# A change to a kernel

A Trainium2 kernel in raw Bass. Each change is traced through the code before it is run; then its result is given, and at the end why.

## The inputs

From the reference program:

~~~python
D_MODEL = 2048
BATCH = 1
SEQ = 256
DEPTH = 1
MEM_LEN = 256
CHUNK = 64
EPS = 1e-6
GLA_HEADS = 4
GLA_DK = D_MODEL // 16
GLA_DV = D_MODEL // 8
GLA_QK = GLA_HEADS * GLA_DK
GLA_V = GLA_HEADS * GLA_DV
GLA_RANK = 16
GLA_TAU = 16.0
GDN_HEADS = 8
GDN_DK = D_MODEL // 16
GDN_DV = D_MODEL // 16
GDN_QK = GDN_HEADS * GDN_DK
GDN_V = GDN_HEADS * GDN_DV
CONV_W = 4
XA_HEADS = 4
XA_DH = D_MODEL // 8
XA_W = XA_HEADS * XA_DH
N_BRANCH = 3
D_FF = ((8 * D_MODEL // 3 + 255) // 256) * 256
IN_SIZES = (GLA_QK, GLA_QK, GLA_V, GLA_RANK, GLA_V,
            2 * GDN_QK + GDN_V, GDN_HEADS, GDN_HEADS, GDN_V,
            XA_W, N_BRANCH * D_MODEL)
W_IN_COLS = sum(IN_SIZES)
kernel_name = "hybrid_gla_gdn_memxattn_macaron"
_drawn_inputs = setup_inputs
def setup_inputs(seed: int = 0) -> dict:
    key = jax.random.key(seed)
    ks = iter(list(jax.random.split(key, 40)))
    L = DEPTH
    def dense(shape, fan_in):
        return jax.random.normal(next(ks), shape, jnp.float32) * (fan_in ** -0.5)
    def gain(n):
        return 1.0 + 0.02 * jax.random.normal(next(ks), (L, n), jnp.float32)
    x = jax.random.normal(next(ks), (BATCH, SEQ, D_MODEL), jnp.float32)
    mem = jax.random.normal(next(ks), (BATCH, MEM_LEN, D_MODEL), jnp.float32)
    dt = jnp.exp(jax.random.uniform(next(ks), (L, GDN_HEADS), jnp.float32,
                                    jnp.log(1e-3), jnp.log(1e-1)))
    gdn_dt_bias = dt + jnp.log(-jnp.expm1(-dt))
    gdn_a_log = jnp.log(jax.random.uniform(next(ks), (L, GDN_HEADS), jnp.float32, 1.0, 16.0))
    return {
        "x": x,
        "mem": mem,
        "n_ffn1_pre": gain(D_MODEL),
        "w_ffn1_gu": dense((L, D_MODEL, 2 * D_FF), D_MODEL),
        "w_ffn1_down": dense((L, D_FF, D_MODEL), D_FF),
        "n_ffn1_post": gain(D_MODEL),
        "n_mix_pre": gain(D_MODEL),
        "w_in": dense((L, D_MODEL, W_IN_COLS), D_MODEL),
        "gla_w_lr2": dense((L, GLA_RANK, GLA_QK), GLA_RANK),
        "gla_b_lr": 0.1 * jax.random.normal(next(ks), (L, GLA_QK), jnp.float32),
        "gla_norm": gain(GLA_DV),
        "gdn_conv": dense((L, CONV_W, 2 * GDN_QK + GDN_V), CONV_W),
        "gdn_a_log": gdn_a_log,
        "gdn_dt_bias": gdn_dt_bias,
        "gdn_norm": gain(GDN_DV),
        "mem_norm": gain(D_MODEL),
        "w_mem_kv": dense((L, D_MODEL, 2 * XA_W), D_MODEL),
        "w_up_gla": dense((L, GLA_V, D_MODEL), GLA_V),
        "w_up_gdn": dense((L, GDN_V, D_MODEL), GDN_V),
        "w_up_xa": dense((L, XA_W, D_MODEL), XA_W),
        "w_out": dense((L, D_MODEL, D_MODEL), D_MODEL),
        "n_mix_post": gain(D_MODEL),
        "n_ffn2_pre": gain(D_MODEL),
        "w_ffn2_gu": dense((L, D_MODEL, 2 * D_FF), D_MODEL),
        "w_ffn2_down": dense((L, D_FF, D_MODEL), D_FF),
        "n_ffn2_post": gain(D_MODEL),
    }
def setup_inputs(seed=0):
    import zlib
    import numpy as np
    out = dict(_drawn_inputs(seed))
    spreads = {}
    factors = {'n_ffn1_pre': 2.868,
     'n_ffn1_post': 4.085,
     'gla_norm': 132.684,
     'gdn_norm': 132.445,
     'mem_norm': 29.717,
     'n_mix_post': 3.944,
     'n_ffn2_pre': 18.825,
     'n_ffn2_post': 93.76,
     'gla_b_lr': 2.807}
    for name, (base, spread) in spreads.items():
        noise = np.random.default_rng([zlib.crc32(name.encode()), seed]).standard_normal(out[name].shape)
        drawn = base * np.exp(spread * noise) if base else spread * noise
        out[name] = __import__('jax').numpy.asarray(drawn.astype(out[name].dtype))
    for name, factor in factors.items():
        out[name] = (out[name] * factor).astype(out[name].dtype)
    return out
~~~

## The kernel

This version passes the check below. Parts that the changes do not touch are left out, as marked.

~~~python
import math
import concourse.bass as bass
from concourse import mybir
from contextlib import ExitStack
D = 2048
SEQ = 256
P = 128
NT = SEQ // P
D_FF = ((8 * D // 3 + 255) // 256) * 256
CW = 512
UK = 2
RING = 4
# ... lines 13 to 21 left out
TAPS = 4
# ... lines 23 to 36 left out
KT_D = D // P
# ... lines 38 to 40 left out
N_GU = D_FF // CW
# ... lines 42 to 47 left out
UB, QB = {}, {}
_u = _q = 0
for _name, _n in PHASES:
    UB[_name], QB[_name] = _u, _q
# ... lines 52 to 60 stand in the diff
SKEW = RING
SPLIT_SMALL = 20
# ... lines 63 to 66 left out
def hybrid_layer(nc, a, out, h_dram, mk_dram, mv_dram):
# ... lines 68 to 74 left out
    with ExitStack() as ctx:
# ... lines 76 to 93 left out
        def sem(name):
            if name not in sems:
                sems[name] = ctx.enter_context(nc.semaphore(name))
            return sems[name]
        def once(name):
            for of, names in ONCE.items():
                if name in names:
                    return sem(of), names.index(name) + 1
# ... lines 102 to 104 left out
        ov = overlay(
            [("act_hi", [P, KT_F, SEQ], f32r), ("act_lo", [P, KT_F, SEQ], f32r)],
            [("u_hi", [P, KT_D, SEQ], f32r), ("u_lo", [P, KT_D, SEQ], f32r),
             ("o_hi", [P, 3, KT_O, SEQ], f32r), ("o_lo", [P, 3, KT_O, SEQ], f32r),
             ("msum", [P, NT, CW], fp32), ("mtmp", [P, NT, CW], fp32)],
# ... lines 110 to 119 stand in the diff
        res_mix, post_mix = ov["res_mix"], ov["post_mix"]
# ... lines 121 to 126 stand in the diff
             ("xqT", [P, 2, SEQ], fp32), ("ge", [P, 2, SEQ], fp32), ("gq", [P, 2, SEQ], fp32),
             ("att", [P, 2, NT, P], fp32), ("rg", [P, NT, 256], fp32),
# ... lines 129 to 134 stand in the diff
        att, rg, mkh, mvh = (ov[k] for k in ("att", "rg", "mkh", "mvh"))
        attx = cb[:, 0, :]
        ov = overlay(
            [("nat", [P, NT, D], fp32), ("res", [P, 2, NT, CW], fp32)],
            [("pr", [P, 4, NT, CW], fp32), ("yr", [P, 10, SEQ], fp32)],
            [("gates", [P, 6, NT, CW], fp32)])
        nat, res, pr, yr, gates = (ov[k] for k in ("nat", "res", "pr", "yr", "gates"))
        turned, swapped = nat[:, 0, D // 2:D], nat[:, 1, D // 2:D]
# ... lines 143 to 168 left out
        vecT = sb("vecT", [P, 4 * KT_D + 4])
# ... lines 170 to 210 left out
        hi_ready, lo_ready, unit_used = sem("hi_ready"), sem("lo_ready"), sem("unit_used")
        raw_full = [sem(f"raw_full{s}") for s in range(RING)]
        acc_out = [sem("acc_out0"), sem("acc_out1")]
        t_done, t_hi, t_lo = sem("t_done"), sem("t_hi"), sem("t_lo")
        def half_tiles(count):
            return 2 * count
        def at(base, i, per, j):
# ... lines 218 to 231 stand in the diff
        block = ctx.enter_context(nc.Block())
        @block.sync
        def _(sp):
            def load(n, j, pieces):
# ... lines 236 to 239 left out
                for src in pieces:
# ... lines 241 to 243 left out
                    sp.dma_start(raw[:, s, :, col:col + w], src).then_inc(raw_full[s], inc)
# ... lines 245 to 294 left out
                        sp.wait_ge(sem("h_ready"), 8 + c + 1)
# ... lines 296 to 298 left out
        def _(pl):
# ... lines 300 to 313 left out
            rows = lambda v: v.rearrange("o (k p) -> (o k) p", p=P)
# ... lines 315 to 325 left out
            for l in range(7):
                m = 1 << l
                upper = lev[:, l, :].rearrange("p (b h m) -> p b h m", h=2, m=m)[:, :, 1, :]
# ... lines 329 to 346 left out
            def rsqrt(k, half=False, t=None):
# ... lines 348 to 351 left out
                pl.tensor_scalar(rsw[:, k, ts], ssum[:, k, ts], f / D, f * EPS, ALU.mult, ALU.add).then_inc(sem("norm_mean"), 1)
                pl.wait_ge(sem("norm_mean"), n)
                pl.tensor_tensor(rs[:, k, ts], rsw[:, k, ts], halfn[:, ts], ALU.pow).then_inc(sem("norm_rs"), 1)
            def store_h(b, c):
                pl.wait_ge(sem("h_ready"), 4 * b + c + 1)
                pl.dma_start(h_v[:, :, c * CW:(c + 1) * CW], nat[:, :, c * CW:(c + 1) * CW]).then_inc(sem("h_stored"), 16)
            def fetch(c):
                if c == 0:
                    pl.wait_ge(unit_used, UB["mem"])
                if c >= 2:
                    pl.wait_ge(sem("h_ready"), c - 1)
                pl.dma_start(res[:, c % 2], x_v[:, :, c * CW:(c + 1) * CW]).then_inc(sem(f"res_in{c % 2}"), 16)
                pl.dma_start(post_a[:, c % 2], a["n_ffn1_post"][:, c * CW:(c + 1) * CW].broadcast_to([P, CW])).then_inc(sem(f"res_in{c % 2}"), 16)
            def fetch_block(b, post):
# ... lines 366 to 388 stand in the diff
            pl.wait_ge(unit_used, UB["mem"])
            w_all = a["w_in"][0].rearrange("(k p) n -> p k n", p=P)
            pl.dma_start(wsm[:, :, 0:RANK], w_all[:, :, IN_LR:IN_LR + RANK]).then_inc(sem("wsm_in"), 16)
            pl.dma_start(wsm[:, :, RANK:32], w_all[:, :, IN_B:IN_B + 2 * GDN_H]).then_inc(sem("wsm_in"), 16)
            for i in range(2):
                pl.wait_ge(sem("mk_ready"), i + 1)
                pl.dma_start(mk_v[:, 4 * i:4 * i + 4, :], mkT[:, :, :]).then_inc(sem("mk_stored"), 16)
                pl.wait_ge(acc_out[1], QB["mem"] // 2 + i + 1)
# ... lines 397 to 399 left out
            pl.wait_ge(unit_used, UB["proj"])
            with pl.Fori(0, NG) as g:
# ... lines 402 to 407 left out
                pl.tensor_tensor(zb[:, :, :].rearrange("p (h t) n -> p h t n", t=NT),
                                 tri[:, :].unsqueeze(1).unsqueeze(1).broadcast_to([P, 2, NT, P]),
                                 gs[:, 0:NT, :].rearrange("p t h -> p h t").unsqueeze(3).broadcast_to([P, 2, NT, P]),
                                 ALU.mult).then_inc(sem("grhs_ready"), 1)
                pl.wait_ge(sem("silu_zr"), g + 1)
                zg4 = zg[:, :, :].rearrange("p t (h n) -> p (t h) n", h=2)
                pl.tensor_tensor(zg4, zg4, dnorm[:, :].unsqueeze(1).broadcast_to([P, 4, P]), ALU.mult).then_inc(sem("zg_ready"), 1)
                pl.tensor_tensor(rg[:, :, :], rg[:, :, :], gnorm[:, :].unsqueeze(1).broadcast_to([P, NT, 256]),
                                 ALU.mult).then_inc(sem("rg_ready"), 1)
                pl.wait_ge(sem("l_ready"), g + 1)
                for l in range(1, 7):
                    dst, src = lleft[l - 1].rearrange("p (u b m) -> p u b m", u=4, m=1 << l), halves(lmat, l, 0)
                    if l == 1:
                        one = ones[:, 0:P // 2].rearrange("p (b m) -> p b m", m=1 << l).unsqueeze(1)
# ... lines 422 to 436 stand in the diff
            rsqrt(R_D2, True, 1)
        @block.tensor
        def _(pe):
            def unit(n, j, hi, lo, k0, par, first, last, before):
                s = j % RING
                pe.wait_ge(lo_ready, n + 1)
                if first and (not isinstance(before, int) or before > 0):
                    pe.wait_ge(acc_out[par], before)
# ... lines 445 to 494 left out
            def transposed(tq, src, pair, free=0):
                if not isinstance(tq, int) or tq - free > 0:
                    pe.wait_ge(t_lo, half_tiles(tq - free))
                v = mix[:, 2 * pair:2 * pair + 2, :].rearrange("p b (k s) -> p (b k) s", s=SEQ)
                for blk in range(4):
                    for t in range(NT):
                        ins = nc.tensor.transpose(v[:, blk, t * P:(t + 1) * P], src[:, t, blk * P:(blk + 1) * P], ident)
                ins.then_inc(t_done, 1)
# ... lines 503 to 527 left out
            def second_rows(f, c):
                if f == 0:
                    pe.wait_ge(sem(f"x_in{4 + c}"), 16)
                else:
                    pe.wait_ge(sem("h_ready"), 4 + c + 1)
# ... lines 533 to 535 left out
                ins.then_inc(t_done, 1)
            def norm_chunk(f, c):
                if f == 0:
                    pe.wait_ge(sem(f"x_in{c}"), 16)
                else:
                    pe.wait_ge(sem("h_ready"), 4 + c + 1)
                transposed((T_X, T_H2)[f] + c, nat[:, :, c * CW:(c + 1) * CW], c % 2, min(c, 1))
# ... lines 543 to 552 stand in the diff
                for i in range(2):
                    for half in range(2):
                        last = (f, i, half) == (1, 1, 1)
                        chunk(at(base, i, 2 * U_F, half * U_F), half * U_F, U_F, act_hi, act_lo, half, q + i, between,
                              skew=SKEW if last else 0)
                        if last:
                            back(at(base, i, 2 * U_F, half * U_F), half * U_F, U_F, act_hi, act_lo, half)
            def memory():
# ... lines 561 to 573 stand in the diff
                        for blk in range(4):
# ... lines 575 to 580 stand in the diff
            def small_steps(j):
                if j == 0:
                    pe.wait_ge(*once("wsm_lo"))
                    for k in range(KT_D):
# ... lines 585 to 603 left out
            def mixer_steps(slot, g):
# ... lines 605 to 763 left out
            def group(g, mixed):
                for c in range(4):
                    chunk(at(UB["proj"], g, 4 * U_D, c * U_D), c * U_D, U_D, u_hi, u_lo, c % 2,
                          QB["proj"] // 2 + g * 2 + c // 2, (lambda j: mixer_steps(j, mixed)) if mixed is not None else small_steps)
# ... lines 768 to 792 stand in the diff
                back(UB["out"] + 3 * U_D, 3 * U_D, U_D, x_hi, x_lo, 1, lambda j: first_rows(1, j - 2) if j >= 2 else None)
            pe.wait_ge(sem("first_consts"), 1)
            pe.wait_ge(sem("gain_in"), 16)
            nc.tensor.transpose(mix[:, 3, 0:KT_D], vec[0:KT_D, :], ident[0:KT_D, 0:KT_D]).then_inc(sem("vecT_done"), 1)
# ... lines 797 to 800 left out
            with pe.Fori(1, N_GU) as i:
# ... lines 802 to 808 stand in the diff
                group(g, g - 1)
            gate_logits(0, NG - 1)
            up(0)
# ... lines 812 to 819 left out
        def _(ac):
# ... lines 821 to 833 left out
            def squares(k, c, src):
                for t in range(NT):
                    n = 8 * k + 2 * c + t
                    if n:
                        ac.wait_ge(sem("squared"), n)
                    act(junk[:, :], src[:, t, :], ACT.Square, accum_out=ssp[:, k, t, c:c + 1]).then_inc(sem("squared"), 1)
# ... lines 840 to 855 left out
            def upper_rows(f, c, t):
                v = mix[:, 2 * c:2 * c + 2, :].rearrange("p b (k s) -> p (b k) s", s=SEQ)
                rows, gain = slice(t * P, (t + 1) * P), (0, 3 * KT_D)[f] + 4 * c
# ... lines 859 to 866 left out
            def upper(tq, dst, pair, gain=None, scale=1.0):
                v = mix[:, 2 * pair:2 * pair + 2, :].rearrange("p b (k s) -> p (b k) s", s=SEQ)
                ac.wait_ge(t_done, tq + 1)
                if gain is None:
                    act(dst, v, ACT.Copy, scale=scale).then_inc(t_hi, 2)
                else:
                    for half in range(2):
                        for blk in (2 * half, 2 * half + 1):
                            ins = act(dst[:, blk, :], v[:, blk, :], ACT.Copy, scale=vecT[:, gain + blk:gain + blk + 1])
                        ins.then_inc(t_hi, 1)
            def blocks(v):
                return v.rearrange("p k (t q l) -> p (k t) q l", t=NT, l=32)
# ... lines 879 to 884 stand in the diff
                    ins = act(dst[:, t, :], acc[:, par, t, :], ACT.Copy, scale=rs[:, k, t:t + 1])
                ins.then_inc(acc_out[par], 1)
            def gu(f, i, first):
                n0, q = UB[f"gu{f + 1}"], QB[f"gu{f + 1}"] // 2
                def tasks(j):
# ... lines 890 to 894 left out
                    if first and f == 0 and j == U_D:
                        ac.wait_ge(sem("vecT_done"), 2)
                        act(vecT[:, KT_D:], mix[:, 3, KT_D:4 * KT_D + 4], ACT.Copy).then_inc(sem("vecT_ready"), 1)
                        act(convT[:, :, :, :].rearrange("p a b c -> p (a b c)"), mix[:, 3, P:P + TAPS * 24],
                            ACT.Copy).then_inc(sem("vecT_ready"), 1)
# ... lines 900 to 902 left out
                    if j == U_D - 1:
                        if first:
                            ac.wait_ge(sem("norm_rs"), norm_at((R_X, R_H2)[f]))
                            ac.wait_ge(t_lo, half_tiles((T_X, T_H2)[f] + 4))
                            if f == 1:
                                ac.wait_ge(sem("h_stored"), 8 * 16)
                        ac.wait_ge(unit_used, at(n0, i, 2 * U_D, j) + 1)
                        if not first:
                            ac.wait_ge(acc_out[1], q + i)
                        for t in range(NT):
                            ins = act(nat[:, t, 0:CW], acc[:, 0, t, :], ACT.Silu, scale=rs[:, (R_X, R_H2)[f], t:t + 1])
                        ins.then_inc(acc_out[0], 1)
                slots(n0, i, 2 * U_D, tasks)
            def first_upper(f, c):
                upper((T_X, T_H2)[f] + c, x_hi[:, 4 * c:4 * c + 4, :], c % 2, (0, 3 * KT_D)[f] + 4 * c)
            def down(f):
                n0, q = UB[f"down{f + 1}"], QB[f"down{f + 1}"] // 2
# ... lines 920 to 952 stand in the diff
                        act(wsmh[:, :, :], wsm[:, :, :], ACT.Copy).then_inc(once("wsm_hi")[0], 1)
# ... lines 954 to 998 left out
            def mixer_steps(slot, g):
# ... lines 1000 to 1004 left out
                if j == 0:
# ... lines 1006 to 1008 left out
                    for b in range(3):
                        for h in range(2):
                            ins = act(conv[:, 2 * b + h, :], mix[:, b, h * SEQ:(h + 1) * SEQ], ACT.Copy,
                                      scale=cwg[:, 3 * (TAPS - 1) + b, h:h + 1])
# ... lines 1013 to 1108 left out
                if j == 26:
                    need("gdn_oT")
                    act(o_hi[:, 1, ds(g * 2, 2), :], m2(0), ACT.Copy).then_inc(sem("gdn_hi"), 1)
            def free_chunk(c, mixed):
                if c < 4:
                    for name in (("gdn_in",), ("gdn_in", "silu_zr"), ("gla_in", "gla_o"), ("xa_in", "silu_zr"))[c]:
                        ac.wait_ge(sem(name), mixed + 1)
                else:
                    groups_done(ac, mixed + 1)
            def group(g, mixed):
                def tasks(j):
                    if mixed is None:
                        small_steps(j)
                    else:
                        mixer_steps(j, mixed)
                    if j in TAKE_AT:
# ... lines 1125 to 1131 stand in the diff
                slots(UB["proj"], g, 4 * U_D, tasks)
            def gate_logits(p, mixed):
# ... lines 1134 to 1140 stand in the diff
                        if mixed is not None:
                            free_chunk(k, mixed)
                        elif k == 0:
                            ac.wait_ge(sem("m_ready"), 2 * p)
# ... lines 1145 to 1151 stand in the diff
                        k = j // U_O
# ... lines 1153 to 1165 stand in the diff
                    if j == 4 * U_D - SKEW - 1:
                        square_rows(None, 1, 0)
# ... lines 1168 to 1173 left out
            for t in range(NT):
                for c in range(2):
                    ac.dma_start(nat[:, t, c * CW:(c + 1) * CW], x_v[:, t, c * CW:(c + 1) * CW]).then_inc(sem(f"x_in{4 * t + c}"), 16)
            for c in (2, 3):
                ac.dma_start(nat[:, :, c * CW:(c + 1) * CW], x_v[:, :, c * CW:(c + 1) * CW]).then_inc(sem(f"x_in{c}"), 16)
# ... lines 1179 to 1210 left out
        def _(ve):
            tt, stt, ts = nc.vector.tensor_tensor, nc.vector.scalar_tensor_tensor, nc.vector.tensor_scalar
# ... lines 1213 to 1221 left out
            def lower(tq, dst, dst_hi, pair, gain=None, scale=None):
                v = mix[:, 2 * pair:2 * pair + 2, :].rearrange("p b (k s) -> p (b k) s", s=SEQ)
                hi = dst_hi.bitcast(fp32)
                if gain is not None:
                    for half in range(2):
                        ve.wait_ge(t_hi, half_tiles(tq) + half + 1)
                        for blk in (2 * half, 2 * half + 1):
                            ins = stt(dst[:, blk, :], v[:, blk, :], vecT[:, gain + blk:gain + blk + 1], hi[:, blk, :],
                                      ALU.mult, ALU.subtract)
                        ins.then_inc(t_lo, 1)
                    return
                ve.wait_ge(t_hi, half_tiles(tq + 1))
                if scale is not None:
                    ins = stt(dst, v, scale, hi, ALU.mult, ALU.subtract)
                else:
                    ins = tt(dst, v, hi, ALU.subtract)
                ins.then_inc(t_lo, 2)
            def first_lower(f, c):
                rows = slice(4 * c, 4 * c + 4)
                lower((T_X, T_H2)[f] + c, x_lo[:, rows, :], x_hi[:, rows, :], c % 2, (0, 3 * KT_D)[f] + 4 * c)
            def lower_rows(f, c, t):
                v = mix[:, 2 * c:2 * c + 2, :].rearrange("p b (k s) -> p (b k) s", s=SEQ)
                rows, gain = slice(t * P, (t + 1) * P), (0, 3 * KT_D)[f] + 4 * c
# ... lines 1245 to 1274 left out
                tt(nat[:, :, cs], nat[:, :, cs], res[:, c % 2], ALU.add).then_inc(sem("h_ready"), 1)
            def gu(f, i, first):
                n0, q = UB[f"gu{f + 1}"], QB[f"gu{f + 1}"] // 2
                k = (R_X, R_H2)[f]
                def tasks(j):
# ... lines 1280 to 1287 left out
                    if j == 9 and not first:
                        rows = ds(i * 4 - 4, 4)
# ... lines 1290 to 1299 left out
            def take_rows(n, b, t):
# ... lines 1301 to 1306 left out
                tt(nat[:, t, cs], acc[:, 1, t, :], block_post[b][:, cs], ALU.mult).then_inc(sem("taken"), 1)
                if t == 1:
                    ve.wait_ge(sem("taken"), 8 * b)
                    nc.vector.engine_nop().then_inc(acc_out[1], 1)
            def turn(f, n, ready):
                ve.wait_ge(acc_out[1], ready)
# ... lines 1313 to 1317 left out
                ins.then_inc(sem("act_turned"), 1)
            def lower_act(n, dst, hi):
                ve.wait_ge(sem("act_hi"), n + 1)
# ... lines 1321 to 1326 stand in the diff
                if b == 0:
                    nc.vector.tensor_copy(nat[:, :, cs], acc[:, par]).then_inc(acc_out[par], 1)
# ... lines 1329 to 1331 left out
                tt(nat[:, 1, cs], acc[:, par, 1, :], block_post[b][:, cs], ALU.mult).then_inc(sem("taken"), 1)
                ve.wait_ge(sem("squared"), 8 * (None, R_OUT, R_D2)[b] + 2 * c + 1)
                tt(nat[:, 0, cs], acc[:, par, 0, :], block_post[b][:, cs], ALU.mult).then_inc(sem("taken"), 1)
                ve.wait_ge(sem("taken"), 8 * (b - 1) + 2 * c + 2)
                ve.wait_ge(sem("squared"), 8 * (None, R_OUT, R_D2)[b] + 2 * c + 2)
                nc.vector.engine_nop().then_inc(acc_out[par], 1)
            def down(f):
                n0, q = UB[f"down{f + 1}"], QB[f"down{f + 1}"] // 2
                def tasks(j):
                    if j == 0 and i == 0:
                        turn(f, (f + 1) * N_GU - 1, q)
                    if j == 9 and i == 0:
# ... lines 1344 to 1354 stand in the diff
                for i in range(2):
                    slots(n0, i, 2 * U_F, tasks, 2 * U_F if (f, i) == (1, 1) else None)
            def memory():
                def tasks(j):
                    if j == 0:
# ... lines 1360 to 1370 stand in the diff
                        tt(wsml[:, :, :], wsm[:, :, :], wsmh[:, :, :].bitcast(fp32), ALU.subtract).then_inc(once("wsm_lo")[0], 1)
                slots(UB["mem"], 0, 4 * U_D, tasks)
            def small_steps(j):
                if j == 2:
                    ve.wait_ge(*once("tanh_b"))
                    ts(st[:, 2], stw[:, 0], 0.5, 0.5, ALU.mult, ALU.add).then_inc(once("beta")[0], 1)
                    tt(stw[:, 1], small[:, :, RANK + GDN_H:32], dtb[:, :].unsqueeze(1).broadcast_to([P, NT, GDN_H]),
                       ALU.add).then_inc(once("a_bias")[0], 1)
                if j == 4:
                    ve.wait_ge(*once("softplus"))
                    stt(stw[:, 2], stw[:, 1], 0.0, stw[:, 2], ALU.max, ALU.add).then_inc(once("softplus_sum")[0], 1)
                    ve.wait_ge(*once("softplus_sum"))
                    stt(st[:, 0], stw[:, 2], -1.0, alog[:, :].unsqueeze(1).broadcast_to([P, NT, GDN_H]), ALU.mult,
                        ALU.mult).then_inc(once("logdecay")[0], 1)
# ... lines 1385 to 1393 left out
            def mixer_steps(slot, g):
# ... lines 1395 to 1468 left out
                for l in range(7):
# ... lines 1470 to 1479 left out
                    if l and j == 7 + 2 * l:
                        need("xz_done", g * 6 + l)
                        upper = halves(xinv, l, 1)
# ... lines 1483 to 1551 left out
                if j == 26:
                    need("gla_hi")
                    tt(o_lo[:, 0, ds(g * 2, 2), :], m2(3), o_hi[:, 0, ds(g * 2, 2), :].bitcast(fp32), ALU.subtract).then_inc(sem("gla_lo"), 1)
                if j == 26:
                    need("gdn_hi")
                    tt(o_lo[:, 1, ds(g * 2, 2), :], m2(0), o_hi[:, 1, ds(g * 2, 2), :].bitcast(fp32), ALU.subtract).then_inc(sem("gdn_lo"), 1)
            def group(g, mixed):
# ... lines 1559 to 1568 stand in the diff
                        k = j // U_O
                        n, br = 2 * p + k // 3, k % 3
# ... lines 1571 to 1577 stand in the diff
                            ve.wait_ge(acc_out[k % 2], QB[f"up{p}"] // 2 + k // 2 + 1)
# ... lines 1579 to 1591 stand in the diff
                        take_rows(None, 1, 0)
                        norm_sum(R_OUT, 0)
# ... lines 1594 to 1664 left out
~~~

## The check

Each version is built for the chip and then run in the instruction-level simulator with its race detector on. The run must end, and the outputs must be finite and agree with the reference within bounds. A version can fail by a data race, a semaphore race, a deadlock, NaN or inf, wrong values, a read of memory that it has not written, or a refusal by the build. The simulator fills memory that was never written with NaN and refuses most reads of bytes that still belong to an earlier tile. The race detector takes semaphore waits and drains, with what follows from them, as order. Queue order serves between TensorE's matmuls and transposes, except in the row-tile case below; on another engine it does not order a compute instruction's write after an earlier compute instruction's read, whatever the distance. It also counts as data races, when nothing orders them, two engines on one PSUM bank and 32-partition quadrant, reads included; two matmuls from different row tiles of one tiling mode into one bank and quadrant; and two Pool instructions in which different Q7 cores both read or both write the same 16 partitions, the cores being counted from each operand's start partition. A wait on an engine's compute instruction covers its earlier compute instructions. Most reads of SBUF or PSUM bytes last written under another tensor's name are refused, padding included.

## Change 1, to the kernel above

~~~diff
--- before.py
+++ after.py
@@ -52,9 +52,13 @@
     _u += _n
     _q += CHUNKS[_name]
 N_UNITS = _u
+MEM_AT, MEM_TIME = (10, 17, 24, 31), 6
+U_AT, U_TIME = (4, 8, 12, 16), 7
+M_TIME = 7
+R_MEMORY, R_MIXIN, R_MIXED = 0, 4, 8
 STEP_AT = ([0, 1, None, 2, 3, 4, 5, None] + list(range(6, 26)) + [None, 26, None] + 32 * [None])
 TAKE_AT = [U_D - 1, 2 * U_D - 1, STEP_AT.index(22) + 2, 4 * U_D - 1, 5 * U_D - 1, 6 * U_D - 1]
-T_X, T_MEM, T_U, T_M, T_H2 = 0, 4, 8, 12, 16
+T_X, T_M3, T_H2 = 0, 4, 5
 R_X, R_MEM, R_D1, R_H1, R_OUT, R_H2, R_D2 = range(7)
 LOADED = 48
 NORMS = [(R_X, None), (R_MEM, None), (R_D1, None), (R_H1, None), (R_OUT, 0), (R_OUT, 1), (R_H2, None), (R_D2, 0), (R_D2, 1)]
@@ -110,10 +114,12 @@
             [("below", [P, 2 * KT_D, SEQ], fp32), ("mkn", [P, NT, CW], fp32), ("mvn", [P, NT, CW], fp32),
              ("mkT", [P, 4, SEQ], fp32), ("wsm", [P, KT_D, 32], fp32), ("wsmh", [P, KT_D, 32], f32r),
              ("wsml", [P, KT_D, 32], f32r), ("small_T", [32, SEQ], fp32)],
+            [("below_turn", [P, 60, SEQ], fp32), ("u_turn", [P, 2, 2, NT * CW], fp32)],
             [("below_post", [P, 80, SEQ], fp32), ("post_a", [P, 2, CW], fp32)],
             [("res_mix", [P, NT, D], fp32), ("post_mix", [P, D], fp32)],
             [("vec", [4 * KT_D + 4, P], fp32), ("convn", [TAPS * 24, P], fp32)])
         act_hi, act_lo, u_hi, u_lo = ov["act_hi"], ov["act_lo"], ov["u_hi"], ov["u_lo"]
+        u_turn = ov["u_turn"]
         o_hi, o_lo, msum, mtmp = ov["o_hi"], ov["o_lo"], ov["msum"], ov["mtmp"]
         mkn, mvn, mkT, wsm, wsmh, wsml = (ov[k] for k in ("mkn", "mvn", "mkT", "wsm", "wsmh", "wsml"))
         small_T, vec, convn, post_a = ov["small_T"], ov["vec"], ov["convn"], ov["post_a"]
@@ -121,6 +127,8 @@
         U4 = [P, 4, P]
         ov = overlay(
             [("x_hi", [P, KT_D, SEQ], f32r), ("x_lo", [P, KT_D, SEQ], f32r)],
+            [("below_mt", [P, 12, SEQ], fp32), ("m_turned", [P, NT * CW], fp32), ("below_ms", [P, 12, SEQ], fp32),
+             ("m_swapped", [P, NT * CW], fp32)],
             [("sq", [P, 8, P], fp32), ("decT", U4, fp32), ("dec", U4, fp32), ("zb", U4, fp32),
              ("kbn", [P, 2, P], fp32), ("kend", [P, 2, P], fp32), ("qe", [P, 2, P], fp32),
              ("zg", [P, NT, 256], fp32), ("gqk", [P, 2, SEQ], fp32), ("cb", [P, NT, P], fp32),
@@ -129,6 +137,7 @@
              ("mkh", [P, 2, SEQ], fp32), ("mvh", [P, 2, 256], fp32)],
             [("res_ffn2", [P, NT, D], fp32), ("post_ffn2", [P, D], fp32)])
         x_hi, x_lo = ov["x_hi"], ov["x_lo"]
+        m_turned, m_swapped = ov["m_turned"][:, :], ov["m_swapped"][:, :]
         block_res, block_post = (None, res_mix, ov["res_ffn2"]), (None, post_mix, ov["post_ffn2"])
         sq, decT, dec, zb, kbn, kend, qe = (ov[k] for k in ("sq", "decT", "dec", "zb", "kbn", "kend", "qe"))
         zg, gqk, cb, xqT, ge, gq = (ov[k] for k in ("zg", "gqk", "cb", "xqT", "ge", "gq"))
@@ -218,14 +227,21 @@
             return base + i * per + j
         def norm_at(k, t=None):
             return NORMS.index((k, t)) + 1
-        def swap_quarters(n):
-            pl = nc.gpsimd
-            pl.wait_ge(sem("act_turned"), n + 1)
-            pl.wait_ge(sem("act_lo"), n + 1)
+        def swap_quarters(dst, src, done):
             for j in range(4):
                 for q in range(4):
-                    pl.dma_start(swapped[32 * j:32 * j + 32, q * 256:(q + 1) * 256],
-                                 turned[32 * q:32 * q + 32, j * 256:(j + 1) * 256]).then_inc(sem("act_swapped"), 16)
+                    nc.gpsimd.dma_start(dst[32 * j:32 * j + 32, q * 256:(q + 1) * 256],
+                                        src[32 * q:32 * q + 32, j * 256:(j + 1) * 256]).then_inc(done, 16)
+        def swap_act(n):
+            nc.gpsimd.wait_ge(sem("act_turned"), n + 1)
+            nc.gpsimd.wait_ge(sem("act_lo"), n + 1)
+            swap_quarters(swapped, turned, sem("act_swapped"))
+        def rows_swapped(r):
+            return sem(f"rows_swapped{r % 2}"), 256 * (r // 2 + 1)
+        def by_block(v):
+            return v.rearrange("p (q k t l) -> p k t q l", q=4, t=NT, l=32)
+        def by_token(v):
+            return v.rearrange("p k (t q l) -> p k t q l", t=NT, l=32)
         def groups_done(eng, count):
             for name in ("gdn_lo", "gla_lo", "xa_lo"):
                 eng.wait_ge(sem(name), count + 1)
@@ -366,23 +382,31 @@
                 pl.dma_start(block_post[b][:, :], post.broadcast_to([P, D])).then_inc(sem("post_in"), 16)
                 pl.wait_ge(sem("h_stored"), 4 * b * 16)
                 pl.dma_start(block_res[b][:, :, :], h_v).then_inc(sem("h_in"), 16)
+            def swap_rows(r, dst, src, before):
+                pl.wait_ge(sem("rows_turned"), r + 1)
+                if before:
+                    pl.wait_ge(sem("rows_lo"), before)
+                swap_quarters(dst, src, rows_swapped(r)[0])
             rsqrt(R_X)
             pl.engine_nop().then_inc(sem("act_lo"), 1)
             for c in range(4):
                 if c == 2:
                     for n in range(N_GU):
-                        swap_quarters(n)
+                        swap_act(n)
+                    pl.wait_ge(sem("act_lo"), N_GU + 1)
                 if c >= 2:
-                    pl.wait_ge(t_done, T_MEM + c - 1)
+                    swap_rows(R_MEMORY + c - 2, swapped, turned, c - 2)
                     pl.wait_ge(sem("squared"), 8 * R_MEM + 2 * (c - 1))
                 pl.dma_start(res[:, c % 2], mem_v[:, :, c * CW:(c + 1) * CW]).then_inc(sem(f"mem_in{c % 2}"), 16)
+            swap_rows(R_MEMORY + 2, swapped, turned, 2)
+            swap_rows(R_MEMORY + 3, swapped, turned, 3)
             rsqrt(R_MEM)
-            pl.wait_ge(t_done, T_MEM + 4)
             fetch(0)
             fetch(1)
             rsqrt(R_D1, True)
             for c in range(4):
                 store_h(0, c)
+                swap_rows(R_MIXIN + c, u_turn[:, c % 2, 1, :], u_turn[:, c % 2, 0, :], R_MIXIN + c - 1 if c >= 2 else 0)
                 if c + 2 < 4:
                     fetch(c + 2)
             rsqrt(R_H1)
@@ -422,15 +446,18 @@
                         pl.tensor_tensor(dst, src, one.broadcast_to([P, 4, P // 4, 2]), ALU.mult).then_inc(sem("lleft_ready"), 1)
                     else:
                         pl.tensor_copy(dst, src).then_inc(sem("lleft_ready"), 1)
+            swap_rows(R_MIXED, m_swapped, m_turned, 0)
+            swap_rows(R_MIXED + 1, m_swapped, m_turned, R_MIXED + 1)
             pl.wait_ge(unit_used, UB["up1"])
             fetch_block(1, a["n_mix_post"])
+            swap_rows(R_MIXED + 2, m_swapped, m_turned, R_MIXED + 2)
             rsqrt(R_OUT, t=0)
             rsqrt(R_OUT, t=1)
             for c in range(4):
                 store_h(1, c)
             rsqrt(R_H2)
             for n in range(N_GU, 2 * N_GU):
-                swap_quarters(n)
+                swap_act(n)
             pl.wait_ge(unit_used, UB["down2"])
             fetch_block(2, a["n_ffn2_post"])
             rsqrt(R_D2, True, 0)
@@ -543,10 +570,6 @@
             def down(f):
                 base, q = UB[f"down{f + 1}"], QB[f"down{f + 1}"] // 2
                 def between(j):
-                    if f == 0 and i == 0 and j in (3, 8, 13, 18):
-                        c = (j - 3) // 5
-                        pe.wait_ge(sem(f"mem_in{c % 2}"), 16 * (c // 2 + 1))
-                        transposed(T_MEM + c, res[:, c % 2], c % 2)
                     if i == 0 and j == U_F - 3:
                         pe.wait_ge(sem("act_lo"), (f + 1) * N_GU + 1)
                 pe.wait_ge(sem("act_lo"), (f + 1) * N_GU)
@@ -561,13 +584,8 @@
                 base, q = UB["mem"], QB["mem"] // 2
                 def between(j):
                     j += 2 * U_D * i
-                    if j in (3, 5, 7, 9):
-                        c = (j - 3) // 2
-                        pe.wait_ge(sem("h_ready"), c + 1)
-                        transposed(T_U + c, nat[:, :, c * CW:(c + 1) * CW], c % 2, min(c, 1))
                     if j in (12, 25):
                         pe.wait_ge(acc_out[0], q + j // 16 + 1)
-                        pe.wait_ge(t_lo, half_tiles(T_U + 4))
                         if j == 25:
                             pe.wait_ge(sem("mk_ready"), 1)
                         v = mix[:, 2:4, :].rearrange("p b (k s) -> p (b k) s", s=SEQ)
@@ -575,6 +593,7 @@
                             for t in range(NT):
                                 ins = nc.tensor.transpose(v[:, blk, t * P:(t + 1) * P], mkn[:, t, blk * P:(blk + 1) * P], ident)
                         ins.then_inc(sem("mk_done"), 1)
+                pe.wait_ge(sem("rows_lo"), R_MEMORY + 4)
                 for i in range(2):
                     for half in range(2):
                         chunk(at(base, i, 2 * U_D, half * U_D), half * U_D, U_D, x_hi, x_lo, half, q + i, between)
@@ -768,25 +787,22 @@
             def gate_logits(p, mixed):
                 for k in range(6):
                     chunk(at(UB[f"gates{p}"], 0, 0, k * U_D), k * U_D, U_D, u_hi, u_lo, k % 2, QB[f"gates{p}"] // 2 + k // 2,
-                          (lambda j: mixer_steps(j, mixed)) if mixed is not None else
-                          (lambda j: mixture(2 * p - 1) if j == 1 else None))
-            def mixture(n):
-                pe.wait_ge(sem("m_ready"), n + 1)
-                transposed(T_M + n, msum[:, :, :], 0)
+                          (lambda j: mixer_steps(j, mixed)) if mixed is not None else None)
             def up(p):
                 groups_done(pe, NG)
                 for n2 in range(2):
                     for br in range(3):
                         k = 3 * n2 + br
                         chunk(UB[f"up{p}"] + k * U_O, k * U_O, U_O, o_hi[:, br], o_lo[:, br], k % 2,
-                              QB[f"up{p}"] // 2 + k // 2, lambda j: mixture(2 * p) if j == 13 else None)
+                              QB[f"up{p}"] // 2 + k // 2)
             def output():
                 def between(j):
                     if j == 1:
-                        mixture(3)
+                        pe.wait_ge(sem("m_ready"), 4)
+                        transposed(T_M3, msum[:, :, :], 0)
                     if j == 5:
-                        pe.wait_ge(t_lo, half_tiles(T_M + 4))
-                pe.wait_ge(t_lo, half_tiles(T_M + 3))
+                        pe.wait_ge(t_lo, half_tiles(T_M3 + 1))
+                pe.wait_ge(sem("rows_lo"), R_MIXED + 3)
                 for c in range(4):
                     chunk(UB["out"] + c * U_D, c * U_D, U_D, x_hi, x_lo, c % 2, QB["out"] // 2 + c // 2, between,
                           skew=SKEW if c == 3 else 0)
@@ -802,7 +818,7 @@
                 gu(0, i, False)
             down(0)
             memory()
-            pe.wait_ge(t_lo, half_tiles(T_U + 4))
+            pe.wait_ge(sem("rows_lo"), R_MIXIN + 4)
             pe.wait_ge(sem("all_consts"), 1)
             group(0, None)
             with pe.Fori(1, NG) as g:
@@ -879,6 +895,10 @@
             def upper_act(n, dst):
                 ac.wait_ge(sem("act_swapped"), 256 * n + 256)
                 act(blocks(dst), swapped.rearrange("p (q b l) -> p b q l", q=4, l=32), ACT.Copy).then_inc(sem("act_hi"), 1)
+            def upper_turned(dst, src, gain, done):
+                for k in range(4):
+                    ins = act(by_token(dst)[:, k], by_block(src)[:, k], ACT.Copy, scale=vecT[:, gain + k:gain + k + 1])
+                ins.then_inc(done, 1)
             def take_out(n, par, dst, k):
                 ac.wait_ge(unit_used, n + 1)
                 for t in range(NT):
@@ -920,33 +940,40 @@
                 def tasks(j):
                     if j == 8 and i == 0:
                         upper_act((f + 1) * N_GU - 1, act_hi[:, KT_F - 4:KT_F, :])
-                    if f == 0 and i == 0 and j in (3, 8, 13, 18):
-                        c = (j - 3) // 5
-                        ac.wait_ge(unit_used, UB["down1"])
-                        upper(T_MEM + c, x_hi[:, 4 * c:4 * c + 4, :], c % 2, 2 * KT_D + 4 * c)
+                    if f == 0 and i == 0 and j in MEM_AT:
+                        c = MEM_AT.index(j)
+                        ac.wait_ge(sem(f"mem_in{c % 2}"), 16 * (c // 2 + 1))
                         squares(R_MEM, c, res[:, c % 2])
+                    if f == 0 and i == 0 and j - MEM_TIME in MEM_AT:
+                        c = MEM_AT.index(j - MEM_TIME)
+                        ac.wait_ge(*rows_swapped(R_MEMORY + c))
+                        upper_turned(x_hi[:, 4 * c:4 * c + 4, :], swapped, 2 * KT_D + 4 * c, sem("rows_hi"))
+                    if f == 0 and i == 0 and j == MEM_AT[3] + MEM_TIME + 3:
+                        ac.wait_ge(acc_out[0], q + 1)
+                        squares(R_D1, 0, nat[:, :, 0:CW])
                     if j % U_F == U_F - 1:
                         par = j // U_F
                         c = 2 * i + par
-                        if f == 0:
+                        if f == 0 and c:
                             ac.wait_ge(acc_out[par], q + i + 1)
                             squares(R_D1, c, nat[:, :, c * CW:(c + 1) * CW])
-                        elif c < 3:
+                        elif f and c < 3:
                             square_product(at(n0, i, 2 * U_F, j), par, 2, c)
-                        else:
+                        elif f:
                             square_rows(n0 + i * 2 * U_F + j, 2, 0)
                             square_rows(n0 + i * 2 * U_F + j, 2, 1)
                 for i in range(2):
                     slots(n0, i, 2 * U_F, tasks, until=2 * U_F if (f, i) == (1, 1) else None)
             def memory():
                 def tasks(j):
-                    if j in (3, 5, 7, 9):
-                        c = (j - 3) // 2
-                        ac.wait_ge(unit_used, UB["mem"])
-                        upper(T_U + c, u_hi[:, 4 * c:4 * c + 4, :], c % 2, KT_D + 4 * c)
-                    if j in (4, 6, 8, 10):
-                        c = (j - 4) // 2
+                    if j in U_AT:
+                        c = U_AT.index(j)
+                        ac.wait_ge(sem("h_ready"), c + 1)
                         squares(R_H1, c, nat[:, :, c * CW:(c + 1) * CW])
+                    if j - U_TIME in U_AT:
+                        c = U_AT.index(j - U_TIME)
+                        ac.wait_ge(*rows_swapped(R_MIXIN + c))
+                        upper_turned(u_hi[:, 4 * c:4 * c + 4, :], u_turn[:, c % 2, 1, :], KT_D + 4 * c, sem("rows_hi"))
                     if j == SPLIT_SMALL:
                         ac.wait_ge(sem("small_in"), 4 * 16)
                         ac.wait_ge(sem("wsm_in"), 2 * 16)
@@ -1125,7 +1152,7 @@
                         c = TAKE_AT.index(j)
                         if mixed is None and c == 0:
                             ac.wait_ge(sem("h_stored"), 4 * 16)
-                            ac.wait_ge(t_lo, half_tiles(T_U + 4))
+                            ac.wait_ge(sem("rows_turned"), R_MIXIN + 4)
                         elif mixed is not None:
                             free_chunk(c, mixed)
                         take_out(at(UB["proj"], g, 4 * U_D, (c + 1) * U_D - 1), c % 2, pr[:, c], R_H1)
@@ -1134,7 +1161,7 @@
                 def tasks(j):
                     if mixed is not None:
                         mixer_steps(j, mixed)
-                    elif j == 1:
+                    elif j == M_TIME:
                         mixture(2 * p - 1)
                     if j in TAKE_AT:
                         k = TAKE_AT.index(j)
@@ -1145,7 +1172,9 @@
                         take_out(UB[f"gates{p}"] + (k + 1) * U_D - 1, k % 2, gates[:, k], R_H1)
                 slots(UB[f"gates{p}"], 0, 6 * U_D, tasks)
             def mixture(n):
-                upper(T_M + n, x_hi[:, 4 * n:4 * n + 4, :], 0, scale=0.5)
+                ac.wait_ge(*rows_swapped(R_MIXED + n))
+                act(blocks(x_hi[:, 4 * n:4 * n + 4, :]), m_swapped.rearrange("p (q b l) -> p b q l", q=4, l=32), ACT.Copy,
+                    scale=0.5).then_inc(sem("rows_hi"), 1)
             def up(p):
                 def tasks(j):
                     if j % U_O == 0:
@@ -1153,13 +1182,13 @@
                         if k == 0:
                             ac.wait_ge(acc_out[1], QB[f"gates{p}"] // 2 + 3)
                         act(gates[:, k], gates[:, k], ACT.Tanh, scale=0.5).then_inc(sem("gate_ready"), 1)
-                    if j == 13:
+                    if j == 12 + M_TIME:
                         mixture(2 * p)
                 slots(UB[f"up{p}"], 0, 6 * U_O, tasks)
             def output():
                 def tasks(j):
                     if j == 1:
-                        mixture(3)
+                        upper(T_M3, x_hi[:, 12:16, :], 0, scale=0.5)
                     if j % U_D == U_D - 1 and j < 3 * U_D:
                         c = j // U_D
                         square_product(UB["out"] + j, c % 2, 1, c)
@@ -1321,6 +1350,18 @@
                 v = lambda t: t.rearrange("p k (t q l) -> p (k t) q l", t=NT, l=32)
                 tt(v(dst), swapped.rearrange("p (q b l) -> p b q l", q=4, l=32), v(hi).bitcast(fp32),
                    ALU.subtract).then_inc(sem("act_lo"), 1)
+            def turn_rows(dst, src, done):
+                for t in range(NT):
+                    ins = nc.vector.transpose(dst.rearrange("p (j k t l) -> p t k j l", j=4, t=NT, l=32)[:, t],
+                                              src[:, t, :].rearrange("p (k j l) -> p k j l", j=4, l=32))
+                ins.then_inc(done, 1)
+            def lower_turned(dst, hi, src, gain, done):
+                for k in range(4):
+                    for t in range(NT):
+                        scale = 0.5 if gain is None else vecT[:, gain + k:gain + k + 1]
+                        ins = stt(by_token(dst)[:, k, t], by_block(src)[:, k, t], scale, by_token(hi)[:, k, t].bitcast(fp32),
+                                  ALU.mult, ALU.subtract)
+                ins.then_inc(done, 1)
             def take_product(n, par, b, c):
                 ve.wait_ge(unit_used, n + 1)
                 cs = slice(c * CW, (c + 1) * CW)
@@ -1344,11 +1385,16 @@
                         lower_act((f + 1) * N_GU - 1, act_lo[:, KT_F - 4:KT_F, :], act_hi[:, KT_F - 4:KT_F, :])
                     if f == 0 and i == 0 and j == 3:
                         ve.wait_ge(sem("vecT_ready"), 3)
-                    if f == 0 and i == 0 and j in (3, 8, 13, 18):
-                        c = (j - 3) // 5
+                    if f == 0 and i == 0 and j in MEM_AT:
+                        c = MEM_AT.index(j)
+                        ve.wait_ge(sem(f"mem_in{c % 2}"), 16 * (c // 2 + 1))
+                        turn_rows(turned, res[:, c % 2], sem("rows_turned"))
+                    if f == 0 and i == 0 and j - MEM_TIME in MEM_AT:
+                        c = MEM_AT.index(j - MEM_TIME)
                         rows = slice(4 * c, 4 * c + 4)
-                        lower(T_MEM + c, x_lo[:, rows, :], x_hi[:, rows, :], c % 2, 2 * KT_D + 4 * c)
-                    if f == 0 and i == 0 and j == 19:
+                        ve.wait_ge(sem("rows_hi"), R_MEMORY + c + 1)
+                        lower_turned(x_lo[:, rows, :], x_hi[:, rows, :], swapped, 2 * KT_D + 4 * c, sem("rows_lo"))
+                    if f == 0 and i == 0 and j == MEM_AT[3] + 1:
                         norm_sum(R_MEM)
                     if j % U_F == U_F - 1 and (f, i, j) != (1, 1, 2 * U_F - 1):
                         take_product(at(n0, i, 2 * U_F, j), j // U_F, 2 * f, 2 * i + j // U_F)
@@ -1360,11 +1406,17 @@
                         norm_sum(R_D1)
                     if j in (1, 3, 5, 7):
                         residual(0, R_D1, (j - 1) // 2)
-                    if j in (3, 5, 7, 9):
-                        c = (j - 3) // 2
+                    if j in U_AT:
+                        c = U_AT.index(j)
+                        ve.wait_ge(unit_used, UB["mem"])
+                        ve.wait_ge(sem("h_ready"), c + 1)
+                        turn_rows(u_turn[:, c % 2, 0, :], nat[:, :, c * CW:(c + 1) * CW], sem("rows_turned"))
+                    if j - U_TIME in U_AT:
+                        c = U_AT.index(j - U_TIME)
                         rows = slice(4 * c, 4 * c + 4)
-                        lower(T_U + c, u_lo[:, rows, :], u_hi[:, rows, :], c % 2, KT_D + 4 * c)
-                    if j == 11:
+                        ve.wait_ge(sem("rows_hi"), R_MIXIN + c + 1)
+                        lower_turned(u_lo[:, rows, :], u_hi[:, rows, :], u_turn[:, c % 2, 1, :], KT_D + 4 * c, sem("rows_lo"))
+                    if j == U_AT[3] + 1:
                         norm_sum(R_H1)
                     if j == SPLIT_SMALL:
                         ve.wait_ge(*once("wsm_hi"))
@@ -1559,10 +1611,13 @@
                 slots(UB["proj"], g, 4 * U_D, small_steps if mixed is None else (lambda j: mixer_steps(j, mixed)))
             def gate_logits(p, mixed):
                 slots(UB[f"gates{p}"], 0, 6 * U_D, (lambda j: mixer_steps(j, mixed)) if mixed is not None else
-                      (lambda j: mixture(2 * p - 1) if j == 1 else None))
+                      (lambda j: mixture(2 * p - 1) if j == M_TIME else turn_mixture() if j == 0 else None))
+            def turn_mixture():
+                turn_rows(m_turned, msum, sem("rows_turned"))
             def mixture(n):
+                ve.wait_ge(sem("rows_hi"), R_MIXED + n + 1)
                 rows = slice(4 * n, 4 * n + 4)
-                lower(T_M + n, x_lo[:, rows, :], x_hi[:, rows, :], 0, scale=0.5)
+                lower_turned(x_lo[:, rows, :], x_hi[:, rows, :], m_swapped, None, sem("rows_lo"))
             def up(p):
                 def tasks(j):
                     if j % U_O == U_O - 1:
@@ -1571,7 +1626,8 @@
                         ve.wait_ge(unit_used, UB[f"up{p}"] + j + 1)
                         ve.wait_ge(sem("gate_ready"), 6 * p + k + 1)
                         if br == 0:
-                            ve.wait_ge(t_done, T_M + n)
+                            if n:
+                                ve.wait_ge(sem("rows_turned"), R_MIXED + n)
                             stt(msum[:, :, :], gates[:, k], 1.0, acc[:, k % 2], ALU.add, ALU.mult).then_inc(acc_out[k % 2], 1)
                         else:
                             stt(mtmp[:, :, :], gates[:, k], 1.0, acc[:, k % 2], ALU.add, ALU.mult).then_inc(acc_out[k % 2], 1)
@@ -1579,13 +1635,15 @@
                             ve.wait_ge(acc_out[(k - 1) % 2], QB[f"up{p}"] // 2 + (k - 1) // 2 + 1)
                             tt(msum[:, :, :], msum[:, :, :], mtmp[:, :, :], ALU.add).then_inc(sem("m_part" if br == 1 else "m_ready"), 1)
                             ve.wait_ge(sem("m_part" if br == 1 else "m_ready"), n + 1)
-                    if j == 13:
+                    if j == 12:
+                        turn_mixture()
+                    if j == 12 + M_TIME:
                         mixture(2 * p)
                 slots(UB[f"up{p}"], 0, 6 * U_O, tasks)
             def output():
                 def tasks(j):
                     if j == 1:
-                        mixture(3)
+                        lower(T_M3, x_lo[:, 12:16, :], x_hi[:, 12:16, :], 0, scale=0.5)
                     if j % U_D == U_D - 1 and j < 3 * U_D:
                         take_product(UB["out"] + j, j // U_D % 2, 1, j // U_D)
                     if j == 4 * U_D - SKEW:
~~~

### Trace

1. Hunks in order.
- Constants: `MEM_AT`, `U_AT`, `M_TIME`; `T_*` renumbered.
- Overlays: `u_turn`, `m_turned`, `m_swapped`.
- Helpers: `swap_quarters` takes operands; `swap_act`, `rows_swapped`, `by_block`, `by_token` are new.
- Pool: `swap_rows` for r = 0 to 10; `t_done` waits gone.
- TensorE: transposes of mem, nat and msum removed except the last msum one; `rows_lo` waits added.
- ScalarE: `upper_turned`; `squares` of R_MEM, R_D1 and R_H1 moved; a `t_lo` wait becomes `rows_turned`.
- VectorE: `turn_rows`, `lower_turned`, `turn_mixture`; `norm_sum` moved.

2. Do the overlays fit? `x_hi` and `x_lo` are 16384 B each. `m_turned` sits at 12288 to 16384 (rows 12 to 15 of `x_hi`), `m_swapped` at 28672 to 32768 (rows 12 to 15 of `x_lo`). `u_turn` starts at 60·1024 = 61440 and ends at 77824. The existing arm ends at `small_T`, 52224, and `post_a` starts at 81920. The arms stay inside 90112 B, so no growth.

3. Is the mapping right? `turn_rows` puts feature block j, row block k, tile t and token l at column 256j + 64k + 32t + l, on partition 32q + feature lane. `dst[32 * j:32 * j + 32, q * 256:(q + 1) * 256]` takes `src[32 * q:..., j * 256:...]`. Partition 32j + lane is then the feature in block k, and `by_block` gives k, t, q, l, matching `by_token`. The gain column `gain + k` is per partition, as needed. Operands have at most three free dims beyond the partition. Values agree.

4. Memory rows, first trip. VectorE at down1 slot 10 waits `mem_in0` 16 and writes `turned`. Its previous reader, the DMA for n = 10, is covered: `lower_act` at slot 9 waited `act_hi`, which followed `act_swapped`. Pool has waited `act_lo` 12 before writing `swapped`. Slot 16 on ScalarE waits `rows_swapped0` 256, then VectorE waits `rows_hi` 1 and increments `rows_lo` to 1.
- Middle: r = 1, slot 17. Pool's `swap_rows(R_MEMORY + c - 2, swapped, turned, c - 2)` at c = 3 waits `rows_turned` 2 and `rows_lo` 1, so `swapped` is free.
- Last: r = 3, slot 31; Pool waits `rows_turned` 4 and `rows_lo` 3; the lower half is at slot 37. Every awaited VectorE step precedes its need.

5. Does reloading `res` overtake its readers? At c = 2 Pool has `rows_turned` 1 and `squared` 8·1 + 2 = 10, so both VectorE and ScalarE have finished with `res[:, 0]`. At c = 3 the values are 2 and 12. Both readers are covered.

6. ScalarE lost `ac.wait_ge(unit_used, UB["down1"])` before writing `x_hi`. VectorE's `turn` at slot 0 waits `acc_out[1]` at q, which comes after the last gate-up chunk; `rows_turned` and `rows_swapped` carry that to ScalarE. That removal does no harm on the printed lines.

7. The counter `squared` needs R_MEM (8 to 16) before R_D1. R_MEM c = 3 is at slot 31, R_D1 c = 0 is moved to 40, c = 1 is at 43. The order holds.

8. Now the memory phase, where Pool mixes swaps with fetches. Its loop is:
`store_h(0, c)`, then `swap_rows(R_MIXIN + c, ...)`, then `if c + 2 < 4: fetch(c + 2)`.
`swap_rows` begins with `pl.wait_ge(sem("rows_turned"), r + 1)`.
- c = 0: waits `h_ready` 1, `rows_turned` 5, issues the swap, then `fetch(2)`.
- c = 1: waits `h_ready` 2, `rows_turned` 6, issues the swap, then `fetch(3)`.
- c = 2: waits `h_ready` 3, `rows_turned` 7, `rows_lo` 5.

VectorE, slot by slot, with `if j in (1, 3, 5, 7): residual(0, R_D1, (j - 1) // 2)` and `U_AT = (4, 8, 12, 16)`:
- slot 1: residual 0, `h_ready` 1.
- slot 3: residual 1, `h_ready` 2.
- slot 4: turn of block 0, `rows_turned` 5.
- slot 5: residual 2, which adds `res[:, 0]` from `fetch(2)`. Pool passed `rows_turned` 5, so this arrives.
- slot 7: residual 3, which adds `res[:, 1]` from `fetch(3)`.
- slot 8: turn of block 1, `rows_turned` 6.

9. Can `fetch(3)` be issued before slot 7? Pool's queue is in order and stands at `rows_turned` 6. Who can raise it to 6? Only `turn_rows`: four memory turns, then block 0, then block 1 at slot 8. The mixture turns come much later. Slot 8 is behind slot 7 on VectorE. Slot 7's residual needs the second pair of `res_in1` increments (the fetched `x` columns and `post_a`), and these are issued only by `fetch(3)`. So Pool waits for slot 8 and VectorE at slot 7 waits for Pool.

10. Is slot 7's wait really there? The head of `residual` is left out. Its printed line is `tt(nat[:, :, cs], nat[:, :, cs], res[:, c % 2], ALU.add)`, and `fetch` increments `res_in{c % 2}` for exactly this reader. In the earlier version `fetch(3)` waited only for `h_ready` 2, so the passing kernel needed that wait to order the DMA with the add. The change does not touch it. If it were absent, the fault would be a race instead.

11. Could ScalarE or TensorE free the pair? ScalarE at slot 8 waits `h_ready` 2 only and gives no `rows_turned`. TensorE consumes units until `lo_ready` stops. Neither supplies the missing step. This is no matter of timing: every schedule meets it.

12. The `u_turn` buffers would otherwise be safe: the swap of block 2 waits `rows_lo` 5, and the turn of block 2 follows VectorE's wait on `rows_hi` 5. Semaphore groups of one parity are separated by the same chain. In the mixture, Pool's `m_swapped` writes wait `rows_lo` 9 and 10; blocks 0 to 2 use the swap, and block 3 keeps the TensorE path, writing rows 12 to 15 only after the others.

13. Weighing: mapping, space and reuse close. The cycle in steps 8 and 9 is certain and comes before any output is stored: VectorE at slot 7 of the memory phase wants `fetch(3)`, and Pool wants the turn of slot 8. The forecast is a deadlock. The small remainder lies in the unprinted head of `residual`.

Verdict before the run: it deadlocks (chance of passing: 3 in 100).

### Result

The version deadlocked.

~~~text
DeadlockException: Deadlock detected!
simulate(): machine quiescent with 44 timeline(s) still parked — deadlock:
  core 0 I-11356: parked on SemWait { wait: SyncWait { sync_type: semaphore, id: 106, ant_name: Some("raw_full3"), wait_mode: sem_ge_imm, wait_value: Some(3360), wait_reg: None }, receive_overhead_ns: 4 }
  core 0 I-13665: parked on SemWait { wait: SyncWait { sync_type: semaphore, id: 138, ant_name: Some("res_in1"), wait_mode: sem_ge_imm, wait_value: Some(64), wait_reg: None }, receive_overhead_ns: 7 }
  core 0 I-15425: parked on SemWait { wait: SyncWait { sync_type: semaphore, id: 101, ant_name: Some("lo_ready"), wait_mode: sem_ge_reg, wait_value: None, wait_reg: Some("SP_tmp_704") }, receive_overhead_ns: 0 }
  core 0 I-2788: parked on SemWait { wait: SyncWait { sync_type: semaphore, id: 132, ant_name: Some("rows_turned"), wait_mode: sem_ge_imm, wait_value: Some(6), wait_reg: None }, receive_overhead_ns: 8 }
  core 0 I-5015: parked on SemWait { wait: SyncWait { sync_type: semaphore, id: 101, ant_name: Some("lo_ready"), wait_mode: sem_ge_imm, wait_value: Some(276), wait_reg: None }, receive_overhead_ns: 29 }
[cut]
~~~

## Trying a fix

Steps 8 and 9 found it. `res_in1` parked at 64 is VectorE's slot 7 `residual`, lacking `fetch(3)`'s pair of 16; `rows_turned` parked at 6 is Pool's `swap_rows` for block 1, ahead of that fetch. Pool must issue each `fetch` before waiting for the turn.

~~~diff
--- before.py
+++ after.py
@@ -407,7 +407,7 @@
             for c in range(4):
                 store_h(0, c)
-                swap_rows(R_MIXIN + c, u_turn[:, c % 2, 1, :], u_turn[:, c % 2, 0, :], R_MIXIN + c - 1 if c >= 2 else 0)
                 if c + 2 < 4:
                     fetch(c + 2)
+                swap_rows(R_MIXIN + c, u_turn[:, c % 2, 1, :], u_turn[:, c % 2, 0, :], R_MIXIN + c - 1 if c >= 2 else 0)
             rsqrt(R_H1)
             pl.wait_ge(unit_used, UB["mem"])
~~~

`fetch(3)` now needs only `h_ready` 2 and `rows_turned` 5, from slots 3 and 4, so slot 7 can finish and slot 8 can turn block 1. `fetch` keeps its `h_ready` waits, so `res` and `post_a` are not overwritten early, and `post_a` lies above `u_turn`. Later swaps wait for `rows_turned` 7 and 8 and `rows_lo` 5 and 6, all given in time. The risk is a fault in the mixture handoff, which has not run yet. Chance of passing: 83 in 100.

The patched version passed the check.

The run confirms that moving `fetch(c + 2)` ahead of the swap breaks the cycle, and that no mixture fault lay behind it; the patched version was not run on a chip. The patch cures the fault and keeps every swap and turn. "Pool must issue each `fetch` before waiting for the turn" is too strong: `fetch(2)` could stay behind block 0's turn at slot 4, since slot 5 needs it.

## Why change 1 failed

The rule is that an in-order queue may not hold a load behind a wait whose increment its consumer gives only after using that load. It comes from the code's order and the message. Before the change, the Pool loop held only `store_h` and `fetch`, whose waits on `h_ready` are met by residuals that come before the one needing the load.

A chip would hang too: the semaphore waits cannot be satisfied, which the Trainium skill's page Debugging Trainium Hangs lists as a cause of hangs (not run on a chip).

The trace in hindsight. Steps 8 and 9 decided it, and both hold. Step 10 rested on the left-out head of `residual`; the first run's parked wait on `res_in1` settles that doubt. The reuse and semaphore claims of step 12 agree with the pass of the patched version, which moved the `swap_rows` call of the memory phase behind `fetch` but left its operands and its waits as they were. Step 6 leaned on `acc_out[1]` at q standing for the end of the gate-up work; that pass agrees with the removal being harmless, but does not test this reason by itself.

To carry over. When a wait on another engine's progress is inserted into an in-order queue that also issues that engine's loads, list what is queued behind the wait and check that none of it is needed before the awaited step, for every trip of the loop.
